# A change to a kernel

A Trainium2 kernel in raw Bass. Each change is traced through the code before it is run; then its result is given, and at the end why.

## The inputs

From the reference program:

~~~python
D_MODEL = 1024
BATCH = 1
SEQ = 512
DEPTH = 2
DEC_BATCH = 8
DEC_SEQ = 4
PAST_LEN = 4096
PAGE_SIZE = 128
N_EVEN = (DEPTH + 1) // 2
N_ODD = DEPTH // 2
N_VMIX = max(N_ODD - 1, 0)
MIX_A = D_MODEL // 2
H_A = 4
DV_A = MIX_A // H_A
DK_A = DV_A // 2
KA_DIM = H_A * DK_A
GK_RANK = 16
GK_NORM = 16.0
MIX_B = D_MODEL - MIX_A
H_B = 4
DV_B = MIX_B // H_B
N_B = 128
KB_DIM = H_B * N_B
SPLIT_SIZES = (KA_DIM, KA_DIM, MIX_A, MIX_A, GK_RANK, KB_DIM, KB_DIM, MIX_B, MIX_B)
IN_EVEN = sum(SPLIT_SIZES)
CHUNK = 64
LB_FLOOR = 1e-20
N_C = 64
H_C = D_MODEL // N_C
D_DECAY_LORA = 64
D_AAA_LORA = 64
D_MV_LORA = 32
D_GATE_LORA = 128
FFN_DIM = -(-8 * D_MODEL // (3 * 256)) * 256
PLE_DIM = 256
RMS_EPS = 1e-6
GN_EPS = 64e-5
kernel_name = 'gla_hgrn2_rwkv7_hybrid_step'
~~~

The reference program's inputs, by name, type and shape:

~~~text
x_prompt: float32 [1, 512, 1024]
x_sample: float32 [8, 4, 1024]
p_prompt: float32 [2, 1, 512, 256]
p_sample: float32 [2, 8, 4, 256]
state_gla: float32 [1, 8, 4, 64, 128]
state_hgrn: float32 [1, 8, 4, 128, 128]
state_rwkv: float32 [1, 8, 16, 64, 64]
state_shift: float32 [1, 8, 1024]
norm_mix: float32 [2, 1024]
norm_ffn: float32 [2, 1024]
norm_ple: float32 [2, 1024]
norm_final: float32 [1024]
w_in_even: float32 [1, 1024, 3600]
w_gk2: float32 [1, 16, 256]
b_gk: float32 [1, 256]
gla_norm: float32 [1, 128]
hgrn_gamma: float32 [1, 512]
hgrn_norm: float32 [1, 128]
w_out_even: float32 [1, 1024, 1024]
rw_mu: float32 [1, 6, 1024]
rw_wr: float32 [1, 1024, 1024]
rw_wk: float32 [1, 1024, 1024]
rw_wv: float32 [1, 1024, 1024]
rw_wo: float32 [1, 1024, 1024]
rw_w0: float32 [1, 1024]
rw_w1: float32 [1, 1024, 64]
rw_w2: float32 [1, 64, 1024]
rw_a0: float32 [1, 1024]
rw_a1: float32 [1, 1024, 64]
rw_a2: float32 [1, 64, 1024]
rw_v0: float32 [0, 1024]
rw_v1: float32 [0, 1024, 32]
rw_v2: float32 [0, 32, 1024]
rw_g1: float32 [1, 1024, 128]
rw_g2: float32 [1, 128, 1024]
rw_kk: float32 [1, 1024]
rw_ka: float32 [1, 1024]
rw_rk: float32 [1, 16, 64]
rw_lnw: float32 [1, 1024]
rw_lnb: float32 [1, 1024]
w_ffn_gate: float32 [2, 1024, 2816]
w_ffn_up: float32 [2, 1024, 2816]
w_ffn_down: float32 [2, 2816, 1024]
w_ple: float32 [2, 256, 1024]
w_ple_gate: float32 [2, 1024, 1024]
~~~

## The kernel

This version passes the check below. Parts that the changes do not touch are left out, as marked.

~~~python
from contextlib import ExitStack
import numpy as np
import concourse.bass as bass
from concourse import mybir
F32 = mybir.dt.float32
F32R = mybir.dt.float32r
ACT = mybir.ActivationFunctionType
ALU = mybir.AluOpType
ds = bass.ds
P = 128
D = 1024
KT = D // P
TP = 512
NB, ST = 8, 4
TS = NB * ST
T = TP + TS
TH = T // 2
FFN = 2816
FT = FFN // P // 2
PLE = 256
RMS_EPS = 1e-6
HA, DKA, HB, NBK, DV = 4, 64, 4, 128, 128
# ... lines 23 to 28 left out
HC, NC = 16, 64
CO = 32
CP = 64
NCP = TP // CP
LEVELSP = 6
GN_EPS = 64e-5
class Signal:
    def __init__(self, sem, name, seen, known):
        self.sem, self.name, self.seen, self.known, self.n = sem, name, seen, known, 0
    def done(self, step):
        self.n += 1
        assert (self.name, step) not in self.seen, (self.name, step)
        self.seen[self.name, step] = self.n
        return self.sem, 1
    def loaded(self, step):
        self.n += 16
        self.seen[self.name, step] = self.n
        return self.sem, 16
    def at(self, step):
        if self.known is not None:
            return self.sem, self.known[self.name, step]
        return self.sem, 1
# ... lines 51 to 53 left out
VCOL = {}
# ... lines 55 to 106 left out
def trunk(nc, a, o, known, seen, stop=99):
    ctx = ExitStack()
    with ctx:
# ... lines 110 to 122 left out
        xh = xs[:, 0:KT * T].rearrange("p (k t) -> p k t", k=KT)
        xl = xs[:, KT * T:2 * KT * T].rearrange("p (k t) -> p k t", k=KT)
        raw = sb("w_raw", [P, 2, FT * P])
# ... lines 126 to 138 left out
        ps = ctx.enter_context(nc.psum_tensor("ps", [P, 8, 512], F32))
        def col(name, i=0):
            half, at, _ = VCOL[name]
            return vec[:, half, at + i:at + i + 1]
        raw_in = [sem("slabA_loaded"), sem("slabB_loaded")]
        head_ok = [sem("slabA_head"), sem("slabB_head")]
        rest_ok = [sem("slabA_rest"), sem("slabB_rest")]
        mm_ok = [sem("productA"), sem("productB")]
        bank_free = [sem("banksA_read"), sem("banksB_read")]
        x_free = sem("input_tile_read")
        def W(name, layer):
            return a[name][layer]
        w_in = W("w_in_even", 0)
        stages = {}
        order = []
        def stage(name, n, units):
            stages[name] = (n, units)
            order.append(name)
        X = (xh, xl)
        for name, n in (("f_b", 2), ("gk", 1), ("k_a", 1), ("q_a", 1), ("q_b", 2), ("v_a", 2), ("i_b", 2), ("g_a", 2),
                        ("g_b", 2)):
            if name == "gk":
                stage("gk", 1, [(w_in, EVEN_IN["gk"], 0, 0, KT, X)])
                continue
            stage(name, n, [(w_in, EVEN_IN[name], 256, 0, KT, X), (w_in, EVEN_IN[name] + 128, 256, 0, KT, X)])
        stage("w_out", 4, [(W("w_out_even", 0), 0, 256, 0, KT, X), (W("w_out_even", 0), 128, 256, 0, KT, X)])
# ... lines 165 to 169 left out
        plew = nc.alloc_sbuf_tensor_at("ple_weight_split", [P, 2, PLE // P, D], F32R, offset=base + 4 * PLEW)
        plew_raw = nc.alloc_sbuf_tensor_at("ple_weight_raw", [P, PLE // P, D], F32, offset=base + 4 * 24000)
        def tail_stages(i):
            for half in range(2):
                c = half * FT * P
                stage(f"up{i}{half}", FT, [(W("w_ffn_gate", i), c, 128, 0, KT, X), (W("w_ffn_up", i), c, 128, 0, KT, X)])
                stage(f"down{i}{half}", 4, [(W("w_ffn_down", i), 0, 256, c, FT, (hid[:, 0], hid[:, 1])),
# ... lines 177 to 186 stand in the diff
        tail_stages(1)
        used = {}
        ab = [0, 0]
        for name in order:
            used[name] = tuple(ab)
            n, units = stages[name]
            for s in range(len(units)):
# ... lines 194 to 203 left out
        def sp_stage(sp, name, between=None):
            n, units = stages[name]
            def load(i):
                for s, (w, c, step, row, kt, _) in enumerate(units):
                    use = used[name][s] + i
                    if not (isinstance(use, int) and use == 0):
                        sp.wait_ge(rest_ok[s], use)
                    src = w[row:row + kt * P, :].rearrange("(k p) n -> p k n", p=P)
                    sp.dma_start(raw[:, s, 0:kt * P].rearrange("p (k n) -> p k n", k=kt),
                                 src[:, :, ds(i * step + c, P)]).then_inc(raw_in[s], 16)
# ... lines 214 to 221 left out
        def act_head(act, name, s, i):
            use, kt = used[name][s] + i, stages[name][1][s][4]
            act.wait_ge(raw_in[s], 16 * use + 16)
            act.wait_ge(mm_ok[s], use)
            act.activation(wh[:, s, 0:kt * P], raw[:, s, 0:kt * P], ACT.Copy).then_inc(head_ok[s], 1)
        def dve_rest(dve, name, s, i):
            use, kt = used[name][s] + i, stages[name][1][s][4]
            dve.wait_ge(head_ok[s], use + 1)
            dve.tensor_tensor(wl[:, s, 0:kt * P], raw[:, s, 0:kt * P], wh[:, s, 0:kt * P].bitcast(F32),
                              ALU.subtract).then_inc(rest_ok[s], 1)
        def ahead(split, eng, name, s, i, last):
            if not last:
                split(eng, name, s, i + 1)
                return
            at = order.index(name) + 1
            while at < len(order) and len(stages[order[at]][1]) <= s:
                at += 1
            if at < len(order):
                split(eng, order[at], s, 0)
        def token_halves(name):
            return (slice(0, TP // 2), slice(TP // 2, T)) if name == "rw_v" else (slice(0, TH), slice(TH, T))
        def unit_products(pe, name, i, s, ready=None, freed=False, between=None):
            _, _, _, _, kt, (uh, ul) = stages[name][1][s]
            use = used[name][s] + i
            pe.wait_ge(head_ok[s], use + 1)
            pe.wait_ge(rest_ok[s], use + 1)
            pe.wait_ge(bank_free[s], use)
            for k in range(kt):
                if ready is not None:
                    ready(pe, k)
                for w, x, first in ((wh, uh, True), (wh, ul, False), (wl, uh, False)):
                    for h, half in enumerate(token_halves(name)):
                        mm = pe.matmul(ps[:, 2 * s + h, 0:half.stop - half.start], w[:, s, k * P:(k + 1) * P],
                                       x[:, k, half], start=first and k == 0, stop=k == kt - 1 and w is wl)
                if freed and k < kt - 1:
                    mm.then_inc(x_free, 1)
# ... lines 258 to 263 stand in the diff
                for s in range(len(units)):
                    unit_products(pe, name, i, s, freed=freed and last and s == len(units) - 1)
            first = 0
            if ready is not None:
                for s in range(len(units)):
                    unit_products(pe, name, 0, s, ready if s == 0 else None, freed and n == 1,
                                  between if s == 0 else None)
                first = 1
            each(pe, n, name, products, first)
        def out2(s):
            return ps[:, 2 * s:2 * s + 2, 0:TH]
        def two(ap):
            return ap.rearrange("p (h t) -> p h t", h=2)
# ... lines 277 to 357 left out
        def act_embed(act):
# ... lines 359 to 368 left out
            for rows, at in pieces:
                act.activation(token_rs[rows, at], token_rs[rows, at], ACT.Ln, bias=eps[rows, 0:1],
                               scale=1.0 / D).then_inc(*E0.act.done(f"ln{at.start}"))
# ... lines 372 to 600 left out
        def pe_even_in(pe):
            for u, (name, i, s, last) in enumerate(even_units):
                between = (lambda: value_rows(pe, u - 1)) if u - 1 in value_tile else None
# ... lines 604 to 1032 left out
        def act_chunks(act):
# ... lines 1034 to 1073 left out
            for first in (0, 4):
                for h in range(first, first + 4):
                    act.wait_ge(*E5.pe.at(f"m{h}"))
                    act.activation(factor[:, h, :], ps[:, 3 + 4 * (h % 2), 0:TP], ACT.Ln, bias=eps_rms,
                                   scale=1.0 / DV).then_inc(*E5.act.done(f"m{h}"))
# ... lines 1079 to 1084 left out
        def dve_chunks(dve):
            for c in range(NCE):
                for kt in range(KTILES):
                    src = ps[:, kv_bank(c, kt), (kt % 4) * DV:(kt % 4 + 1) * DV]
# ... lines 1089 to 1257 left out
        def tail_of(i):
            S = Section(f"ple_in{i}")
            last = [(bank_free[s], used[f"up{i}0"][s]) for s in range(2)]
# ... lines 1261 to 1347 left out
            tiles = [(j, j // 2, j % 2) for j in range(8)]
            def pe_ple(pe):
                for j, it, s in tiles:
                    unit_products(pe, name, it, s, tile_ready(norm_p) if j == 0 else None,
                                  between=(lambda: pe_mean(pe, norm_p)) if j == 0 else None)
# ... lines 1353 to 1402 left out
        F = Section("final")
# ... lines 1404 to 1416 left out
        def act_final(act):
            gained(act, KT - 1)
            act.wait_ge(*F.pe.at("mean"))
            for rows, at in ((slice(0, P), slice(0, 4)), (slice(0, TS), slice(4, 5))):
                act.activation(norm_y.rs[rows, at], ps[rows, 7, at], ACT.Ln, bias=eps[rows, 0:1],
                               scale=1.0 / D).then_inc(*F.act.done(f"ln{at.start}"))
# ... lines 1423 to 1489 left out
        DECAY = float(np.exp(-0.5))
        O0 = Section("odd_mix")
        O1 = Section("odd_proj")
# ... lines 1493 to 1495 left out
        a_of = lambda t: tiles_k[:, t, 0:T]
        r_of = lambda t: tiles_k[:, t, T:2 * T]
        rows_p = tiles_k[:, :, 0:2 * TP]
        keys_p = lambda t, b: tiles_k[:, t, 0:2 * TP].rearrange("p (n s t) -> p n s t", n=NCP, s=2)[:, :, b ^ t % 2, :]
        keys_s = lambda t, b: tiles_k[:, t, 2 * TP + b * TS:2 * TP + (b + 1) * TS]
        qrF = mix[:, 8704:17408].rearrange("p (i s t) -> p i s t", i=KT, s=2)
        by64 = lambda ap: ap.rearrange("p (n t) -> p n t", t=CP)
        dx = cols(17408, KT, T)
# ... lines 1504 to 1506 left out
        xn = cols(21760, KT, T)
# ... lines 1508 to 1510 left out
        ymix = cols(SC0, 2, T)
        t1, t2, e1, e2 = (cols(SC0 + (2 + i) * T, T) for i in range(4))
        gs = cols(SC0 + 6 * T, T)
        omka = mix[:, SC0 + 7 * T:SC0 + 7 * T + KT]
# ... lines 1515 to 1519 left out
        wc = raw[:, :, D + TH:D + TH + 96].rearrange("p s (i n) -> p s i n", i=4)
        down_x, down_dx = ([r_of(at + k // 4)[:, k % 4 * P:(k % 4 + 1) * P] for k in range(KT)] for at in (6, 4))
        low2 = [nc.alloc_sbuf_tensor_at(f"odd_low_rank_{k}", [P, 3 * P], F32, offset=at + 4 * (D + FT * P * slot))
# ... lines 1523 to 1527 left out
        s16 = tab[0:HC, 0:T]
# ... lines 1529 to 1532 left out
        hsel = tab[:, 928:1056].rearrange("p (k h) -> p k h", k=KT)
        batO = tab[:, 1056:1064]
        lvP = odd_levels[:, :].rearrange("p (l t) -> p l t", l=LEVELSP)
        def pool_low(pool):
            for i in range(2):
                pool.wait_ge(mm_ok[i], used["ple0"][i])
            pool.dma_start(tab[:, 0:1064], a["odd_tables"]).then_inc(*O0.dma.loaded("tab"))
            pool.dma_start(odd_levels[:, :], a["odd_levels"]).then_inc(*O0.dma.loaded("levels"))
            for m, name in enumerate(("rw_w1", "rw_a1")):
                for k in (0, 4):
                    at = r_of(6 + k // 4)[:, 0:4 * P].rearrange("p (k n) -> p k n", k=4)
                    pool.dma_start(at[:, :, 64 * m:64 * m + 64], a[name][0][k * P:(k + 4) * P, :].rearrange(
                        "(k p) n -> p k n", p=P)).then_inc(*O0.dma.loaded(f"{name}{k}"))
            for k in range(3):
                at = slice(3 * P * k, min(3 * P * (k + 1), D))
                for r, name in ((slice(0, 64), "rw_w2"), (slice(64, P), "rw_a2")):
                    pool.dma_start(low2[k][r, 0:at.stop - at.start], a[name][0][:, at]).then_inc(
                        *O0.dma.loaded("all" if k == 2 and name == "rw_a2" else f"{name}{k}"))
            pool.wait_ge(*O0.dma.at("all"))
            for k in range(KT):
                for m, at in ((0, 1), (1, 4)):
                    side = slice(64 * m, 64 * m + 64)
                    pool.tensor_scalar(down_dx[k][:, side], down_x[k][:, side], col("rw_mu", 8 * at + k), None,
                                       ALU.mult).then_inc(*O0.pool.done(f"down{k}{m}"))
        low_tiles = {2: ((2, 0), (4, 1), (6, 2)), 3: ((1, 3), (3, 4), (5, 5)), 4: ((1, 6), (4, 7))}
        t_of = lambda i: (t1, t2, e1, e2)[i % 4]
        def pe_r(pe):
            for s in range(2):
                pe.wait_ge(head_ok[s], used["rw_r"][s] + 1)
                pe.wait_ge(rest_ok[s], used["rw_r"][s] + 1)
                pe.wait_ge(bank_free[s], used["rw_r"][s])
            pe.wait_ge(*O0.dma.at("all"))
            pe.wait_ge(*O0.pool.at(f"down{KT - 1}1"))
            for q in range(KT + 4):
                if q < KT:
                    pe.wait_ge(*O0.dve.at(f"dx{q}"))
                    for w, x in ((down_x, xn), (down_dx, dx)):
                        for h in range(2):
                            mm = pe.matmul(ps[:, 4 + h, 0:TH], w[q], x[:, q, h * TH:(h + 1) * TH],
                                           start=q == 0 and w is down_x, stop=q == KT - 1 and w is down_dx)
                    if q == KT - 1:
                        mm.then_inc(*O0.pe.done("low"))
                if 1 <= q < KT + 1:
                    pe.wait_ge(*O1.dve.at(f"rw_rl{q - 1}"))
                for s, k in ((0, q - 1), (1, q - 4)):
                    if 0 <= k < KT:
# ... lines 1579 to 1586 stand in the diff
                for h, tokens in enumerate(token_halves(name)):
                    mm = pe.matmul(ps[:, 2 * s + h, 0:tokens.stop - tokens.start], w[:, s, k * P:(k + 1) * P], x[:, k, tokens],
                                   start=first and k == 0, stop=k == kt - 1 and w is wl)
            return mm
        def low_rank(u):
            def up(pe, k):
                for at, i in low_tiles.get(u, ()):
                    if at == k:
                        if i == 0:
                            pe.wait_ge(*O0.act.at("la"))
                            pe.wait_ge(*O0.dve.at("omka"))
                            pe.transpose(ps[0:72, 7, 0:P], shT[:, 0:72], ident[:, :]).then_inc(*O0.pe.done("shift"))
                        for b, r, name in ((4, slice(0, 64), "w2"), (6, slice(64, P), "a2")):
                            if i > 0:
                                pe.wait_ge(*O0.act.at(f"{name[0]}{i - 1}"))
                            elif name == "a2":
                                pe.wait_ge(*O0.dve.at("shift"))
                            for h in range(2):
                                mm = pe.matmul(ps[:, b + h, 0:TH], low2[i // 3][r, i % 3 * P:(i % 3 + 1) * P],
                                               low[r, h * TH:(h + 1) * TH], start=True, stop=True)
                            mm.then_inc(*O0.pe.done(f"{name}{i}"))
            return up
        def act_r(act):
            x_head(act, "rw_r")
            for u in range(KT):
# ... lines 1612 to 1614 left out
                act.wait_ge(mm_ok[s], used["rw_r"][s] + i + 1)
# ... lines 1616 to 1618 left out
                act.activation(two(r_of(u)), out2(s), ACT.Copy).then_inc(bank_free[s], 1)
                if u == 0:
                    act.wait_ge(*O0.pe.at("low"))
                    act.activation(two(low[0:64, :]), ps[0:64, 4:6, 0:TH], ACT.Tanh).then_inc(*O0.act.done("lw"))
                    act.activation(two(low[64:P, :]), ps[64:P, 4:6, 0:TH], ACT.Copy).then_inc(*O0.act.done("la"))
                for _, k in low_tiles.get(u + 1, ()):
                    act.wait_ge(*O0.pe.at(f"w2{k}"))
                    if k >= 4:
                        act.wait_ge(*O1.dve.at(f"mid{k - 4}"))
                    act.activation(two(t_of(k)), ps[:, 4:6, 0:TH], ACT.Sigmoid, bias=col("rw_w0", k)).then_inc(
                        *O0.act.done(f"w{k}"))
                    act.wait_ge(*O0.pe.at(f"a2{k}"))
                    act.activation(two(a_of(k)), ps[:, 6:8, 0:TH], ACT.Sigmoid, bias=col("rw_a0", k)).then_inc(
# ... lines 1632 to 1639 left out
        def shifted(dve, k):
            dve.wait_ge(*norm_o.s.dve.at(f"y{k}"))
            last = vec[:, 1, VCOL["state_shift"][1]:VCOL["state_shift"][1] + 64].rearrange("p (b k) -> p k b", k=KT)
# ... lines 1643 to 1647 left out
            dve.tensor_tensor(d4[:, :, 0], last[:, k, :], x4[:, :, 0], ALU.subtract).then_inc(*O0.dve.done(f"dx{k}"))
        def dve_r(dve):
            dve.wait_ge(*norm_o.s.act.at("rstd"))
            normal(dve, 0)
            for k in range(KT):
# ... lines 1653 to 1657 left out
                dve.wait_ge(*O0.dve.at(f"dx{k}"))
                mixed(dve, "rw_r", k)
            x_rest(dve, "rw_r", KT - 1)
            for u in range(KT):
# ... lines 1662 to 1664 left out
                dve.wait_ge(mm_ok[s], used["rw_r"][s] + i + 1)
                ahead(dve_rest, dve, "rw_r", s, i, u >= KT - 2)
                if u == 0:
# ... lines 1668 to 1670 left out
                    dve.tensor_scalar(omka, vec[:, 1, VCOL["rw_ka"][1]:VCOL["rw_ka"][1] + KT], -1.0, 1.0, ALU.mult,
                                      ALU.add).then_inc(*O0.dve.done("omka"))
                if u == 1:
                    dve.wait_ge(*O0.pe.at("shift"))
                    dve.tensor_copy(lioS, ps[0:72, 7, 0:P]).then_inc(*O0.dve.done("shift"))
                for _, k in low_tiles.get(u, ()):
                    decay_sums(dve, k)
        def decay_sums(dve, k):
            dve.wait_ge(*O0.act.at(f"w{k}"))
            dve.tensor_tensor_scan(qrF[:, k, 1, :], resetO, t_of(k), 0.0, ALU.mult, ALU.add).then_inc(*O0.dve.done(f"b{k}"))
            dve.wait_ge(*O0.dve.at(f"b{k}"))
            dve.tensor_tensor(qrF[:, k, 0, :], qrF[:, k, 1, :], t_of(k), ALU.subtract)
            first = qrF[:, k, :, 0:TP].rearrange("p s (n h t) -> p s n h t", h=2, t=CO)[:, :, :, 0, :]
            middle = wc[:, k // 4, k % 4, 0:NCP]
            dve.tensor_copy(middle, first[:, 1, :, CO - 1]).then_inc(*O1.dve.done(f"half{k}"))
            dve.wait_ge(*O1.dve.at(f"half{k}"))
            dve.tensor_tensor(first, first, middle.unsqueeze(1).unsqueeze(3).to_broadcast([P, 2, NCP, CO]),
                              ALU.subtract).then_inc(*O1.dve.done(f"mid{k}"))
        lioS = r_of(KT - 1)[0:72, 0:P]
        def pool_shift(pool):
            pool.wait_ge(*O0.dve.at("shift"))
            pool.dma_start(o["shift_prompt"].rearrange("i b (k c) -> (i b k) c", c=P), lioS[0:KT, :]).then_inc(out_sem, 16)
# ... lines 1693 to 1699 stand in the diff
            if k >= 3:
                dve.wait_ge(*O1.dve.at(f"{name}l{k - 3}"))
            elif name != seq[0]:
                dve.wait_ge(*O1.dve.at(f"{seq[seq.index(name) - 1]}l{KT - 1}"))
            dve.scalar_tensor_tensor(out=slots_of(name)[k % 3], in0=two(dx[:, k, :]),
                                     scalar=col("rw_mu", 8 * mixes[name] + k), in1=two(xn[:, k, :]), op0=ALU.mult,
                                     op1=ALU.add).then_inc(*O1.dve.done(f"{name}y{k}"))
        def dve_x(dve, name):
            for k in range(3):
                mixed(dve, name, k)
            for k in range(KT):
                x_rest(dve, name, k)
                if k + 3 < KT:
                    mixed(dve, name, k + 3)
        def x_rest(dve, name, k):
            dve.wait_ge(*O1.act.at(f"{name}h{k}"))
# ... lines 1716 to 1730 stand in the diff
            return ready
        def units_of(name):
            n, units = stages[name]
            return [(i, s, len(units) * i + s, i == n - 1) for i in range(n) for s in range(len(units))]
        def plain(eng_split, name):
            def run(eng):
                for i, s, t, last in units_of(name):
# ... lines 1738 to 1801 stand in the diff
            pe.matmul(ps[:, 4 + t % 3, :], spread_n[:, t * P:(t + 1) * P], n16[:, 0:TP], start=True, stop=True).then_inc(
                *O1.pe.done(f"sp{t}"))
        def pool_spread(pool):
            pool.wait_ge(*O1.dve.at(f"end{KT - 1}"))
            pool.wait_ge(*O1.act.at(f"k0{KT - 1}"))
# ... lines 1807 to 1870 stand in the diff
                ahead(dve_rest, dve, "rw_v", s, i, last)
                if t == 0:
                    dve.wait_ge(*O1.dve.at(f"rw_vl{KT - 1}"))
                dve.tensor_copy(v_of(t).rearrange("p (h k) t -> p h k t", h=2), ps[:, 2 * s:2 * s + 2, 0:TP // 2].rearrange(
                    "p h (k t) -> p h k t", k=4))
                dve.tensor_copy(v_sample[:, t, :], ps[:, 2 * s + 1, TP // 2:T - TP // 2]).then_inc(bank_free[s], 1)
                if t >= 2:
# ... lines 1878 to 1882 left out
            dve.tensor_tensor(qrF[:, :, 0, TP:T], qrF[:, :, 0, TP:T], tails, ALU.mult)
            ends = tiles_k[:, :, 2 * TP + TS:2 * TP + 2 * TS]
            dve.tensor_tensor(ends, ends, tails, ALU.mult).then_inc(*O1.dve.done("nrm"))
        def normed(dve, t):
            dve.wait_ge(*O1.pe.at(f"sp{t}"))
            dve.tensor_tensor(qrF[:, t, 0, 0:TP], qrF[:, t, 0, 0:TP], ps[:, 4 + t % 3, :], ALU.mult)
            dve.tensor_tensor(keys_p(t, 1), keys_p(t, 1), by64(ps[:, 4 + t % 3, :]), ALU.mult).then_inc(*O1.dve.done(f"nm{t}"))
        odd_parts = [
# ... lines 1891 to 1897 stand in the diff
        tile_heads = [(i, p, c) for i in range(KT // 2) for p in range(2) for c in range(2)]
        places = [(i, p, g) for i in range(4) for p in range(2) for g in range(2)]
        places2 = [(i, p) for i in range(4) for p in range(2)]
        id32 = mix[:, SC0 + 3072:SC0 + 3072 + CO]
        id64 = mix[:, SC0 + 3104:SC0 + 3104 + CP]
        g2, spread = quad[:, 0:D], quad[0:HC, D:2 * D]
        free = mix[:, 21760:24320]
# ... lines 1905 to 2056 left out
        def act_stream(act, m):
            par = m % 2
            for kind, x in parts_of(m):
# ... lines 2060 to 2065 left out
                if "act" in readers(m, kind, x):
                    act.wait_ge(*O2.pe.at(name))
                    if kind == "st":
                        dst, src = hs[:, :, :, x, :], ps[:, bank_of(m, 0), :].rearrange("p (i b v) -> p i b v", i=4, b=2)
                    elif m == SAMPLE and kind == "P":
                        dst, src = pps[0][:, 0:P], ps[:, bank_of(m, 0), 0:P]
                    elif m == SAMPLE and kind == "vt":
                        dst, src = vu_sample, ps[:, bank_of(m, 0), :].rearrange("p (i g v) -> p i g v", i=4, g=2)
                    elif m == SAMPLE:
                        dst, src = kb_sample.rearrange("p i b c -> p i (b c)"), ps[:, bank_of(m, 0), :].rearrange(
                            "p (i c) -> p i c", i=KT // 2)
                    elif kind == "vt":
                        dst, src = values_in(m, 0)
                    elif kind == "kt":
                        dst = rows_p[:, :, P * m:P * m + P].rearrange("p (b t) x -> p b t x", b=2)
                        src = both(m, 512).rearrange("p b (t x) -> p b t x", t=4)
                    else:
                        dst = (aTs if kind == "aT" else pps)[par].rearrange("p (c x) -> p c x", c=2)
                        src = both(m, 256)
# ... lines 2085 to 2094 left out
        def scores_to(eng, p):
            for g in range(2):
                r = 64 * p + 32 * g
                dst = aTs[0][r:r + 32, 0:P].rearrange("p (n t) -> p n t", t=CO)
                src = sc_sample[64 * p + 32:64 * p + 64, g, :, 0:CO]
# ... lines 2100 to 2124 left out
        def dve_stream(dve, m):
# ... lines 2126 to 2134 left out
            for kind, x in parts_of(m):
# ... lines 2136 to 2141 left out
                if "dve" in readers(m, kind, x):
# ... lines 2143 to 2182 left out
                    else:
                        dst, src = values_in(m, 1)
# ... lines 2185 to 2290 left out
        def act_chunk(act, n, go_on):
# ... lines 2292 to 2300 left out
            src = ps[half(0) if n < SAMPLE else slice(32, 64), 2:4, 256:512].rearrange("p g (i v) -> p g i v", i=4)
# ... lines 2302 to 2310 left out
        def dve_chunk(dve, n, go_on):
# ... lines 2312 to 2315 left out
            src = ps[half(1) if n < SAMPLE else slice(96, 128), 2:4, 256:512].rearrange("p g (i v) -> p g i v", i=4)
# ... lines 2317 to 2346 left out
        def pe_state_rows(pe, b):
# ... lines 2348 to 2351 left out
            for i in range(KT):
                src = hs[:, i // 2, i % 2, b, :] if b < NB else hst[:, i, :]
# ... lines 2354 to 2652 left out
    for _ in range(2):
# ... lines 2654 to 2667 left out
~~~

## The check

Each version is built for the chip and then run in the instruction-level simulator with its race detector on. The run must end, and the outputs must be finite and agree with the reference within bounds. A version can fail by a data race, a semaphore race, a deadlock, NaN or inf, wrong values, a read of memory that it has not written, or a refusal by the build. The simulator fills memory that was never written with NaN and refuses most reads of bytes that still belong to an earlier tile.

## Change 1, to the kernel above

~~~diff
--- before.py
+++ after.py
@@ -177,10 +177,7 @@
                                             (W("w_ffn_down", i), 128, 256, c, FT, (hid[:, 0], hid[:, 1]))])
             stage(f"ple{i}", 4, [(W("w_ple_gate", i), 0, 256, 0, KT, X), (W("w_ple_gate", i), 128, 256, 0, KT, X)])
         tail_stages(0)
-        for name in ("r", "k", "g1", "v"):
-            if name == "g1":
-                stage("rw_g1", 1, [(W("rw_g1", 0), 0, 0, 0, KT, X)])
-                continue
+        for name in ("r", "k", "v"):
             w = W(f"rw_w{name}", 0)
             stage(f"rw_{name}", 4, [(w, 0, 256, 0, KT, X), (w, 128, 256, 0, KT, X)])
         stage("rw_o", 4, [(W("rw_wo", 0), 0, 256, 0, KT, X), (W("rw_wo", 0), 128, 256, 0, KT, X)])
@@ -258,6 +255,22 @@
                 if between is not None and k == kt // 2:
                     between()
             mm.then_inc(mm_ok[s], 1)
+        PAIR_LAG = 4
+        def last_pair(pe, name, between):
+            n = stages[name][0]
+            for q in range(KT + PAIR_LAG):
+                for s, k in ((0, q), (1, q - PAIR_LAG)):
+                    if k == 0:
+                        pe.wait_ge(head_ok[s], used[name][s] + n)
+                        pe.wait_ge(rest_ok[s], used[name][s] + n)
+                        pe.wait_ge(bank_free[s], used[name][s] + n - 1)
+                    if 0 <= k < KT:
+                        mm = tile_products(pe, name, s, k)
+                        if k == KT - 1:
+                            mm.then_inc(mm_ok[s], 1)
+                        elif s == 1:
+                            mm.then_inc(x_free, 1)
+                between(q)
         def pe_stage(pe, name, ready=None, freed=False, between=None):
             n, units = stages[name]
             def products(i, last):
@@ -1579,8 +1592,9 @@
                         mm = tile_products(pe, "rw_r", s, k)
                         if k == KT - 1:
                             mm.then_inc(mm_ok[s], 1)
-            for u in range(2, KT):
-                unit_products(pe, "rw_r", u // 2, u % 2, low_rank(u), u == KT - 1)
+            for u in range(2, KT - 2):
+                unit_products(pe, "rw_r", u // 2, u % 2, low_rank(u))
+            last_pair(pe, "rw_r", lambda q: None)
         def tile_products(pe, name, s, k):
             _, _, _, _, kt, (uh, ul) = stages[name][1][s]
             for w, x, first in ((wh, uh, True), (wh, ul, False), (wl, uh, False)):
@@ -1693,7 +1707,7 @@
             pool.dma_start(o["shift_sample"].rearrange("i b (k c) -> (i b k) c", c=P), lioS[KT:72, :]).then_inc(
                 out_sem, 16)
         mixes = {"rw_r": 0, "rw_k": 2, "rw_g1": 5, "rw_v": 3}
-        seq = ["rw_r", "rw_k", "rw_g1", "rw_v"]
+        seq = ["rw_r", "rw_k", "rw_v"]
         def slots_of(name):
             return two(ymix[:, 1, :]), raw[:, :, D:D + TH], two(ymix[:, 0, :]) if seq.index(name) < 2 else two(resetO)
         def mixed(dve, name, k):
@@ -1716,15 +1730,16 @@
             dve.tensor_tensor(two(xl[:, k, :]), slots_of(name)[k % 3], two(xh[:, k, :].bitcast(F32)),
                               ALU.subtract).then_inc(*O1.dve.done(f"{name}l{k}"))
         def act_x(act, name):
-            at = seq.index(name)
             for k in range(KT):
-                if k < KT - 1:
-                    act.wait_ge(x_free, (KT - 1) * (at - 1) + k + 1)
-                else:
-                    for s in range(2):
-                        act.wait_ge(mm_ok[s], used[name][s])
-                act.wait_ge(*O1.dve.at(f"{name}y{k}"))
-                act.activation(two(xh[:, k, :]), slots_of(name)[k % 3], ACT.Copy).then_inc(*O1.act.done(f"{name}h{k}"))
+                act_x_tile(act, name, k)
+        def act_x_tile(act, name, k):
+            if k < KT - 1:
+                act.wait_ge(x_free, (KT - 1) * (seq.index(name) - 1) + k + 1)
+            else:
+                for s in range(2):
+                    act.wait_ge(mm_ok[s], used[name][s])
+            act.wait_ge(*(v_mixed_by(k) if name == "rw_v" else O1.dve).at(f"{name}y{k}"))
+            act.activation(two(xh[:, k, :]), slots_of(name)[k % 3], ACT.Copy).then_inc(*O1.act.done(f"{name}h{k}"))
         def x_ready(name):
             def ready(pe, k):
                 pe.wait_ge(*O1.dve.at(f"{name}l{k}"))
@@ -1738,64 +1753,127 @@
                     eng.wait_ge(mm_ok[s], used[name][s] + i + 1)
                     ahead(eng_split, eng, name, s, i, last)
             return run
+        late_bufs = [xn[:, k, :] for k in range(3)]
+        def bufs(t):
+            return (e1, t1, t2) if t < KT - 1 else late_bufs
+        def v_mixed_by(k):
+            return O1.dve
+        def key_factor(act, t):
+            if t == KT - 1:
+                act.wait_ge(*O1.dve.at(f"rw_vl{KT - 1}"))
+            act.activation(bufs(t)[2], a_of(t), ACT.Identity, scale=col("rw_ka", t), bias=omka[:, t:t + 1]).then_inc(
+                *O1.act.done(f"f{t}"))
+        def key_squares(act, t, s):
+            sq, raw_k, _ = bufs(t)
+            if 0 < t < KT - 1:
+                act.wait_ge(*O1.pe.at(f"nn{t - 1}"))
+            act.activation(two(sq), out2(s), ACT.Square, scale=col("rw_kk", t)).then_inc(*O1.act.done(f"sq{t}"))
+            if 0 < t < KT - 1:
+                act.wait_ge(*O1.dve.at(f"end{t - 1}"))
+            act.activation(two(raw_k), out2(s), ACT.Copy, scale=col("rw_kk", t)).then_inc(*O1.act.done(f"k{t}"))
+        def key_decays(act, t):
+            act.wait_ge(*O1.dve.at(f"mid{t if t else KT - 1}"))
+            if t == 0:
+                act.activation(wc[:, :, :, 0:NCP], wc[:, :, :, 0:NCP], ACT.Exp, scale=-DECAY).then_inc(*O1.act.done("halves"))
+            if t > 0:
+                act.wait_ge(*O1.dve.at(f"end{t - 1}"))
+            act.activation(e2, qrF[:, t, 1, :], ACT.Exp, scale=DECAY).then_inc(*O1.act.done(f"e2{t}"))
+            act.activation(qrF[:, t, 1, :], qrF[:, t, 1, :], ACT.Exp, scale=-DECAY)
+            act.activation(qrF[:, t, 0, :], qrF[:, t, 0, :], ACT.Exp, scale=-DECAY).then_inc(*O1.act.done(f"e{t}"))
+        def keys_out(act, t):
+            scaled_k = bufs(t)[2]
+            act.wait_ge(*O1.dve.at(f"be{t}"))
+            act.activation(keys_p(t, 0), by64(scaled_k[:, 0:TP]), ACT.Copy)
+            act.activation(keys_s(t, 0), scaled_k[:, TP:T], ACT.Copy).then_inc(*O1.act.done(f"k0{t}"))
         def act_k(act):
-            for i, s, t, last in units_of("rw_k"):
-                if t == KT - 1:
-                    act_x(act, "rw_g1")
+            key_factor(act, 0)
+            for i, s, t, last in units_of("rw_k")[:KT - 2]:
                 act.wait_ge(mm_ok[s], used["rw_k"][s] + i + 1)
                 ahead(act_head, act, "rw_k", s, i, last)
-                if t == KT - 1:
-                    act_g1(act)
-                    act_x(act, "rw_v")
-                if t > 0:
-                    act.wait_ge(*O1.pe.at(f"nn{t - 1}"))
-                act.activation(two(e1), out2(s), ACT.Square, scale=col("rw_kk", t)).then_inc(*O1.act.done(f"sq{t}"))
-                if t > 0:
-                    act.wait_ge(*O1.dve.at(f"end{t - 1}"))
-                act.activation(two(t1), out2(s), ACT.Copy, scale=col("rw_kk", t)).then_inc(*O1.act.done(f"k{t}"))
-                act.wait_ge(*O1.dve.at(f"mid{t if t else KT - 1}"))
-                if t == 0:
-                    act.activation(wc[:, :, :, 0:NCP], wc[:, :, :, 0:NCP], ACT.Exp, scale=-DECAY).then_inc(*O1.act.done("halves"))
-                act.activation(e2, qrF[:, t, 1, :], ACT.Exp, scale=DECAY).then_inc(*O1.act.done(f"e2{t}"))
-                act.activation(qrF[:, t, 1, :], qrF[:, t, 1, :], ACT.Exp, scale=-DECAY)
-                act.activation(qrF[:, t, 0, :], qrF[:, t, 0, :], ACT.Exp, scale=-DECAY).then_inc(*O1.act.done(f"e{t}"))
-                act.wait_ge(*O1.dve.at(f"be{t}"))
-                act.activation(keys_p(t, 0), by64(t2[:, 0:TP]), ACT.Copy)
-                act.activation(keys_s(t, 0), t2[:, TP:T], ACT.Copy).then_inc(*O1.act.done(f"k0{t}"))
+                key_squares(act, t, s)
+                key_decays(act, t)
+                keys_out(act, t)
+                key_factor(act, t + 1)
+            for k in range(4):
+                act_x_tile(act, "rw_v", k)
+            act.wait_ge(mm_ok[0], used["rw_k"][0] + 4)
+            ahead(act_head, act, "rw_k", 0, 3, True)
+            for k in range(4, KT):
+                act_x_tile(act, "rw_v", k)
+            key_squares(act, KT - 2, 0)
+            act.wait_ge(mm_ok[1], used["rw_k"][1] + 4)
+            ahead(act_head, act, "rw_k", 1, 3, True)
+            key_factor(act, KT - 1)
+            key_squares(act, KT - 1, 1)
+            key_decays(act, KT - 2)
+            keys_out(act, KT - 2)
+            key_decays(act, KT - 1)
+            keys_out(act, KT - 1)
+            act.wait_ge(*O1.pe.at(f"g1{KT - 1}"))
+            act.activation(two(gs), ps[:, 6:8, 0:TH], ACT.Sigmoid).then_inc(*O1.act.done("gs"))
         def act_v(act):
             for i, s, t, last in units_of("rw_v"):
                 act.wait_ge(mm_ok[s], used["rw_v"][s] + i + 1)
                 ahead(act_head, act, "rw_v", s, i, last)
-                if t == 1:
+                if t == 2:
                     act.wait_ge(*O1.dve.at("n16"))
                     act.activation(n16, n16, ACT.Ln, scale=float(2.0 ** 17)).then_inc(*O1.act.done("ln"))
                     act.wait_ge(*O1.act.at("ln"))
                     act.activation(n16, n16, ACT.Exp, scale=-0.5, bias=bias17[0:HC]).then_inc(*O1.act.done("rs"))
+        g1_after = {0: (0,), 1: (1, 2), 2: (3,), 3: (4, 5), 4: (6,), 5: (7,)}
         def pe_k(pe):
-            for i, s, t, last in units_of("rw_k"):
-                unit_products(pe, "rw_k", i, s, x_ready("rw_k") if t == 0 else None, t == KT - 1)
+            for i, s, t, last in units_of("rw_k")[:KT - 2]:
+                unit_products(pe, "rw_k", i, s, x_ready("rw_k") if t == 0 else None)
                 if t == 0:
                     pe.wait_ge(*O0.act.at(f"a{KT - 1}"))
                 else:
                     k_sums(pe, t - 1)
-            pe_stage(pe, "rw_g1", x_ready("rw_g1"), freed=True)
+                for j in g1_after[t]:
+                    gate_products(pe, j)
+            last_pair(pe, "rw_k", lambda q: k_sums(pe, KT - 3) if q == 6 else None)
             unit_products(pe, "rw_v", 0, 0, x_ready("rw_v"))
+            k_sums(pe, KT - 2)
+            unit_products(pe, "rw_v", 0, 1)
             k_sums(pe, KT - 1)
-            for i, s, t, last in units_of("rw_v")[1:]:
+            for i, s, t, last in units_of("rw_v")[2:]:
                 unit_products(pe, "rw_v", i, s)
-                if t >= 2:
-                    spread_norm(pe, t - 2)
-            for t in range(KT - 2, KT):
-                spread_norm(pe, t)
+                for j in spread_after.get(t, ()):
+                    spread_norm(pe, j)
             for t in range(KT):
                 mm = pe.matmul(ps[:, 7, t * TS:(t + 1) * TS], spread_n[:, t * P:(t + 1) * P], n16[:, TP:T],
                                start=t == 0, stop=t == KT - 1, skip_group_check=True)
             mm.then_inc(*O1.pe.done("sps"))
+        spread_after = {3: (0,), 4: (1, 2), 5: (3, 4), 6: (5, 6), 7: (7,)}
+        gate_slots = two(ymix[:, 1, :]), raw[:, :, D:D + TH]
+        def gate_products(pe, j):
+            pe.wait_ge(*O1.dma.at("g12"))
+            pe.wait_ge(*O1.pool.at(f"gy{j}"))
+            for h in range(2):
+                mm = pe.matmul(ps[:, 6 + h, 0:TH], low2[j // 3][:, j % 3 * P:(j % 3 + 1) * P], gate_slots[j % 2][:, h, :],
+                               start=j == 0, stop=j == KT - 1)
+            mm.then_inc(*O1.pe.done(f"g1{j}"))
+        def mixed_on_pool(pool, slot, mu, k, done):
+            pool.scalar_tensor_tensor(out=slot, in0=two(dx[:, k, :]), scalar=col("rw_mu", 8 * mu + k), in1=two(xn[:, k, :]),
+                                      op0=ALU.mult, op1=ALU.add).then_inc(*O1.pool.done(done))
+        def pool_k(pool):
+            pool.wait_ge(*O0.pe.at(f"a2{KT - 1}"))
+            for j in range(3):
+                n = min(3, KT - 3 * j)
+                pool.dma_start(low2[j][:, 0:n * P].rearrange("p (k n) -> p k n", k=n),
+                               a["rw_g1"][0][3 * j * P:(3 * j + n) * P, :].rearrange("(k p) n -> p k n", p=P)).then_inc(
+                    *O1.dma.loaded(f"g1{j}"))
+            pool.wait_ge(*O1.dve.at(f"rw_kl{KT - 1}"))
+            for j in range(KT):
+                if j >= 2:
+                    pool.wait_ge(*O1.pe.at(f"g1{j - 2}"))
+                mixed_on_pool(pool, gate_slots[j % 2], mixes["rw_g1"], j, f"gy{j}")
         n16 = e1[0:HC, :]
         spread_n = mix[0:HC, SC0 + 2 * T:SC0 + 2 * T + D]
         def spread_norm(pe, t):
             if t == 0:
                 pe.wait_ge(*O1.act.at("rs"))
+                pe.wait_ge(*O1.dve.at("s16"))
+                pe.wait_ge(*O1.act.at("gs"))
                 pe.wait_ge(*O1.dma.at("spread"))
             if t >= 3:
                 pe.wait_ge(*O1.dve.at(f"nm{t - 3}"))
@@ -1807,64 +1885,75 @@
             pool.dma_start(spread_n, a["key_spread"]).then_inc(*O1.dma.loaded("spread"))
         def k_sums(pe, t):
             pe.wait_ge(*O1.act.at(f"sq{t}"))
-            for h in range(2):
-                mm = pe.matmul(ps[0:HC, 4 + h, 0:TH], hsel[:, t, :], e1[:, h * TH:(h + 1) * TH], start=t == 0,
+            pe.wait_ge(*O1.dve.at(f"s{t}"))
+            for j, (src, h) in enumerate(((bufs(t)[0], 0), (bufs(t)[0], 1), (t2s, 0), (t2s, 1))):
+                mm = pe.matmul(ps[32 * j:32 * j + HC, 4, 0:TH], hsel[:, t, :], src[:, h * TH:(h + 1) * TH], start=t == 0,
                                stop=t == KT - 1)
             mm.then_inc(*O1.pe.done(f"nn{t}"))
-            pe.wait_ge(*O1.dve.at(f"s{t}"))
-            for h in range(2):
-                mm = pe.matmul(ps[0:HC, 6 + h, 0:TH], hsel[:, t, :], t2s[:, h * TH:(h + 1) * TH], start=t == 0,
-                               stop=t == KT - 1)
-            mm.then_inc(*O1.pe.done(f"s{t}"))
         t2s = ymix[:, 0, :]
+        def key_product(dve, s, t):
+            _, _, scaled_k = bufs(t)
+            dve.wait_ge(*O1.act.at(f"f{t}"))
+            dve.wait_ge(*O1.act.at(f"k{t}"))
+            dve.tensor_tensor(two(scaled_k), two(scaled_k), out2(s), ALU.mult).then_inc(*O1.dve.done(f"kp{t}"))
+            dve.wait_ge(*O1.dve.at(f"kp{t}"))
+            dve.sem_inc(bank_free[s], 1)
+        def key_tile(dve, t):
+            _, raw_k, scaled_k = bufs(t)
+            if t > 0:
+                dve.wait_ge(*O1.pe.at(f"nn{t - 1}"))
+            dve.scalar_tensor_tensor(out=t2s, in0=scaled_k, scalar=col("rw_rk", t), in1=r_of(t), op0=ALU.mult,
+                                     op1=ALU.mult).then_inc(*O1.dve.done(f"s{t}"))
+            dve.wait_ge(*O1.act.at(f"e{t}"))
+            grown = qrF[:, t, 1, :]
+            dve.tensor_copy(wc[:, t // 4, t % 4, 8:16], by64(grown[:, 0:TP])[:, :, CP - 1])
+            dve.tensor_copy(wc[:, t // 4, t % 4, 16:24], grown[:, TP:T].rearrange("p (b t) -> p b t", t=ST)[:, :, ST - 1]
+                            ).then_inc(*O1.dve.done(f"wc{t}"))
+            dve.wait_ge(*O1.dve.at(f"s{t}"))
+            dve.tensor_tensor(scaled_k, scaled_k, e2, ALU.mult).then_inc(*O1.dve.done(f"k0{t}"))
+            dve.wait_ge(*O1.dve.at(f"wc{t}"))
+            dve.tensor_tensor(grown, r_of(t), grown, ALU.mult)
+            dve.wait_ge(*O1.dve.at(f"k0{t}"))
+            dve.tensor_tensor(e2, a_of(t), e2, ALU.mult).then_inc(*O1.dve.done(f"be{t}"))
+            dve.tensor_tensor(qrF[:, t, 0, :], raw_k, qrF[:, t, 0, :], ALU.mult)
+            dve.wait_ge(*O1.dve.at(f"be{t}"))
+            dve.tensor_tensor(keys_p(t, 1), by64(raw_k[:, 0:TP]), by64(e2[:, 0:TP]), ALU.mult)
+            dve.tensor_tensor(keys_s(t, 1), raw_k[:, TP:T], e2[:, TP:T], ALU.mult).then_inc(*O1.dve.done(f"end{t}"))
+        def v_tiles(dve, tiles):
+            for k in tiles:
+                if k == 0:
+                    dve.wait_ge(*O1.pe.at(f"g1{KT - 1}"))
+                    for j in range(3):
+                        mixed(dve, "rw_v", j)
+                x_rest(dve, "rw_v", k)
+                if k + 3 < KT:
+                    mixed(dve, "rw_v", k + 3)
         def dve_k(dve):
-            for i, s, t, last in units_of("rw_k"):
-                if t == KT - 1:
-                    dve_x(dve, "rw_g1")
+            for i, s, t, last in units_of("rw_k")[:KT - 2]:
                 dve.wait_ge(mm_ok[s], used["rw_k"][s] + i + 1)
                 ahead(dve_rest, dve, "rw_k", s, i, last)
-                if t == KT - 1:
-                    plain(dve_rest, "rw_g1")(dve)
-                    dve_x(dve, "rw_v")
-                if t > 0:
-                    dve.wait_ge(*O1.act.at(f"k0{t - 1}"))
-                dve.tensor_scalar(t2, a_of(t), col("rw_ka", t), omka[:, t:t + 1], ALU.mult,
-                                  ALU.add).then_inc(*O1.dve.done(f"f{t}"))
-                dve.wait_ge(*O1.dve.at(f"f{t}"))
-                dve.wait_ge(*O1.act.at(f"k{t}"))
-                dve.tensor_tensor(two(t2), two(t2), out2(s), ALU.mult).then_inc(*O1.dve.done(f"kp{t}"))
-                dve.wait_ge(*O1.dve.at(f"kp{t}"))
-                dve.sem_inc(bank_free[s], 1)
-                if t > 0:
-                    dve.wait_ge(*O1.pe.at(f"s{t - 1}"))
-                dve.scalar_tensor_tensor(out=t2s, in0=t2, scalar=col("rw_rk", t), in1=r_of(t), op0=ALU.mult,
-                                         op1=ALU.mult).then_inc(*O1.dve.done(f"s{t}"))
-                dve.wait_ge(*O1.act.at(f"e{t}"))
-                grown = qrF[:, t, 1, :]
-                dve.tensor_copy(wc[:, t // 4, t % 4, 8:16], by64(grown[:, 0:TP])[:, :, CP - 1])
-                dve.tensor_copy(wc[:, t // 4, t % 4, 16:24], grown[:, TP:T].rearrange("p (b t) -> p b t", t=ST)[:, :, ST - 1]
-                                ).then_inc(*O1.dve.done(f"wc{t}"))
-                dve.wait_ge(*O1.dve.at(f"s{t}"))
-                dve.tensor_tensor(t2, t2, e2, ALU.mult).then_inc(*O1.dve.done(f"k0{t}"))
-                dve.wait_ge(*O1.dve.at(f"wc{t}"))
-                dve.tensor_tensor(grown, r_of(t), grown, ALU.mult)
-                dve.wait_ge(*O1.dve.at(f"k0{t}"))
-                dve.tensor_tensor(e2, a_of(t), e2, ALU.mult).then_inc(*O1.dve.done(f"be{t}"))
-                dve.tensor_tensor(qrF[:, t, 0, :], t1, qrF[:, t, 0, :], ALU.mult)
-                dve.wait_ge(*O1.dve.at(f"be{t}"))
-                dve.tensor_tensor(keys_p(t, 1), by64(t1[:, 0:TP]), by64(e2[:, 0:TP]), ALU.mult)
-                dve.tensor_tensor(keys_s(t, 1), t1[:, TP:T], e2[:, TP:T], ALU.mult).then_inc(*O1.dve.done(f"end{t}"))
+                key_product(dve, s, t)
+                key_tile(dve, t)
+            v_tiles(dve, range(4))
+            dve.wait_ge(mm_ok[0], used["rw_k"][0] + 4)
+            ahead(dve_rest, dve, "rw_k", 0, 3, True)
+            v_tiles(dve, range(4, KT))
+            key_product(dve, 0, KT - 2)
+            dve.wait_ge(mm_ok[1], used["rw_k"][1] + 4)
+            ahead(dve_rest, dve, "rw_k", 1, 3, True)
+            key_product(dve, 1, KT - 1)
+            key_tile(dve, KT - 2)
+            key_tile(dve, KT - 1)
             dve.wait_ge(*O1.act.at("halves"))
             later = wc[:, :, :, NCP:2 * NCP - 1]
             dve.tensor_tensor(later, later, wc[:, :, :, 1:NCP], ALU.mult).then_inc(*O1.dve.done("decays"))
-            dve.wait_ge(*O1.pe.at(f"s{KT - 1}"))
-            dve.tensor_scalar(two(n16), ps[0:HC, 4:6, 0:TH], 1e-24, None, ALU.max).then_inc(*O1.dve.done("n16"))
-            dve.tensor_copy(two(s16), ps[0:HC, 6:8, 0:TH]).then_inc(*O1.dve.done("s16"))
-        def act_g1(act):
-            for i, s, t, last in units_of("rw_g1"):
-                act.wait_ge(mm_ok[s], used["rw_g1"][s] + i + 1)
-                ahead(act_head, act, "rw_g1", s, i, last)
-                act.activation(two(gs), out2(s), ACT.Sigmoid).then_inc(bank_free[s], 1)
+            dve.wait_ge(*O1.pe.at(f"nn{KT - 1}"))
+            for h in range(2):
+                mm = dve.tensor_scalar(n16[:, h * TH:(h + 1) * TH], ps[32 * h:32 * h + HC, 4, 0:TH], 1e-24, None, ALU.max)
+            mm.then_inc(*O1.dve.done("n16"))
+            for h in range(2):
+                mm = dve.tensor_copy(s16[:, h * TH:(h + 1) * TH], ps[64 + 32 * h:64 + 32 * h + HC, 4, 0:TH])
+            mm.then_inc(*O1.dve.done("s16"))
         def dve_v(dve):
             for i, s, t, last in units_of("rw_v"):
                 dve.wait_ge(mm_ok[s], used["rw_v"][s] + i + 1)
@@ -1891,7 +1980,7 @@
             dict(gpsimd=pool_low),
             dict(tensor=lambda e: pe_norm(e, norm_o), scalar=lambda e: act_norm(e, norm_o)),
             dict(tensor=pe_r, scalar=act_r, vector=dve_r, gpsimd=pool_shift),
-            dict(tensor=pe_k, scalar=act_k, vector=dve_k),
+            dict(tensor=pe_k, scalar=act_k, vector=dve_k, gpsimd=pool_k),
             dict(scalar=act_v, vector=dve_v, gpsimd=pool_spread),
         ]
         SAMPLE = NCP
~~~

### Trace

1. Hunks in order.
- Stage list: `rw_g1` leaves the slab pipeline, so one unit on s=0 goes and the `used` counts shift.
- New `last_pair`: slabs 0 and 1 interleaved, lag 4; touches `head_ok`, `rest_ok`, `bank_free`, `mm_ok`, `x_free`.
- `pe_r`: u=2..5 as units, u=6,7 as `last_pair`.
- `seq` loses `rw_g1`.
- `act_x` is split into `act_x_tile`.
- Key phase: helpers, `late_bufs` in `xn[:, 0:3]`, factor moved from DVE to ACT, gate products in banks 6,7, `pool_k`, `g1` weights into `low2`, sums packed in bank 4 at partitions 0/32/64/96, new spread schedule, `gs` from banks 6:8.
- `odd_parts` gains `gpsimd=pool_k`.

2. `last_pair` counts. The final unit i=n-1 has use = used+n-1. `unit_products` would wait head/rest ≥ used+n and bank_free ≥ used+n-1; the new waits are the same. Trips: q=0..3 only s=0; q=4 s=0,k=4 and s=1,k=0; q=7 s=0,k=7 gives `mm_ok[0]`; q=11 s=1,k=7 gives `mm_ok[1]`. `x_free` rises for s=1, k=0..6: seven increments, as `freed` gave. The s=0 use of tile k is four q earlier on the same in-order PE, so the count truly frees `xh[:, k]`.

3. `x_free` targets. `seq.index("rw_k")`=1 gives 1..7 and `rw_v`=2 gives 8..14. The pair of `rw_r` supplies 7 and that of `rw_k` 7 more. Tile 7 waits both `mm_ok` at `used[name][s]`. Counts agree.

4. Slots. `rw_k` (index 1) uses ymix1, raw tail, ymix0; `rw_v` (index 2) uses ymix1, raw tail, resetO. Does Pool overwrite a live slot? It waits `rw_kl{KT-1}`, after DVE's last read, and each l waits ACT's h. For j≥2 it waits `g1{j-2}`, the PE reader. DVE's `rw_v` mixing waits `g1{KT-1}` at k=0. `t2s` is ymix0, which neither gate nor `rw_v` uses. Closed.

5. Weights. `low2` tiles are 3P wide; n is 3,3,2, so 8 tiles. The DMAs wait `a2{KT-1}`, the last PE read of `low2` (w2 of the same tile is earlier in PE order). PE waits `g12`, 48, the sum of three DMAs, hence full completion of all. Spread reaches 64; its issue follows `end7`, which follows DVE's wait on `g17`, so it cannot fill the 48.

6. Gate banks. At t=0 PE waits `a{KT-1}` before gate 0: ACT's last read of banks 6,7 is done. Products j: t=0→0, 1→1,2, 2→3, 3→4,5, 4→6, 5→7. Only j=0 starts, j=7 stops, and `k_sums` now uses only bank 4, so nothing clears the group's bits. Shapes: [128,128] weights by 272 columns, within a bank. Pool operands are all SBUF; a GpSimd ban exists only for PSUM. Pool `scalar_tensor_tensor` with an AP scalar is new on that engine; the Trainium skill does not say it is illegal there.

7. Packed sums. Outputs `ps[32*j:32*j+16, 4, 0:272]`, j=0..3, 1088 bytes of a 2048-byte bank. Four `start` matmuls at t=0 in one bank: do they clear each other? The skill's PSUM page gives the zero region as bank × quadrants written, so the four groups are independent; column tiles at 0/32/64/96 are legal starts on the TensorE page. Readers take 0,32 for n16 and 64,96 for s16, matching j order (squares halves, then t2s halves). One increment `nn{t}` on the last matmul covers all, as matmuls finish in order. Each tensor read has one PSUM input.

8. Key loop, t=0..5. `key_factor(0)` writes t2 on ACT: is `decay_sums(5)` still reading t2? The `rw_k` tiles make ACT wait `rw_ky{k}`. The call place of the `rw_k` mixing is left out; the same dependence guards e1 (k=6, decayed later on DVE), which ACT also writes at t=0. A DVE count past k=6's read also covers k=5's, so t2 asks nothing more than e1. For `key_factor(t+1)`, ACT waited `be{t}` in `keys_out`; DVE's s and k0 reads of t2 precede be. `a_of(t)` is ACT-written, and PE's waits on a0..a7 return to ACT through mm_ok or x_free. `keys_p` overwrites a_of/r_of only after be.

9. Tail, checking for a cycle. After t=5 heads for both i=3 units exist (split at t=4,5), and bank_free comes from `key_product` 4 and 5. The pair runs; at q=6 `k_sums(5)` needs sq5 and s5, already issued. `x_free` 8..11 arises at q=4..7; ACT does tiles 0..3, DVE answers l0..l3 and mixes up to 6. `mm_ok[0]` comes at q=7, both split `rw_v` slab 0, then tiles 4..7 follow with q=8..11. `rw_v` unit 0 on PE needs `bank_free[0]` from `key_product(0,6)`, which needs k6; `key_squares(6)` needs nn5 and end5, done. Then `key_product(1,7)` needs f7 (after `rw_vl7`) and k7, neither needing nn6. `key_tile(6)` gives s6, PE gives nn6, `key_tile(7)` gives s7, nn7 follows. ACT alternates decays and outputs 6 then 7 in DVE's order. No cycle.

10. `late_bufs` in xn tiles 0..2. Former readers, the last on each engine: PE low products, Pool gate mixes, DVE `rw_v` mixes. `key_factor(7)` waits `rw_vl7`, after DVE's `g17`, after gy7. Closed. Later overwriters: `free = mix[:, 21760:24320]` covers these columns, but its users are left out, as is `v_of`; nothing printed shows an early write there. e1 becomes n16 after nn7; spread lands in t1/t2 after end7 and k07.

11. Spread. `spread_norm(0)` waits rs, s16, gs: bank 4 readers and the bank 6,7 reader finished. Schedule: after unit 3→0; 4→1,2; 5→3,4; 6→5,6; 7→7. If DVE norms t-2 after unit t (those lines are left out), trip t=3 waits sp1, issued after unit 4, whose bank_free was incremented at DVE t=2 before normed(0). Unit 5 needs t=3's increment, which precedes normed(1). sp4 needs nm1, sp6 needs nm3 from trip 5, sp7 needs nm4 from trip 6; each is supplied. The n16 Ln at ACT t=2 precedes sp0 after unit 3, and DVE wrote n16 before `dve_v`. No stall. `sps` in bank 7 is after gs.

12. PSUM shared readers. ACT Square/Copy and DVE's product read the same out2(s), but DVE waits `k{t}`, after both. Around tiles 6/7 DVE reads banks 0,1 while ACT reads 2,3. Then `bank_free` is incremented after `kp{t}`. No collision.

13. Weighing. No definite fault appears. Riskiest new access: ACT's write of `xn[:, 2, :]`, closed by `act.wait_ge(*O1.dve.at(f"rw_vl{KT - 1}"))` with DVE's `g1{KT - 1}` wait. Residual risks are the builder's view of the Pool instruction and of four quadrant groups in one bank, and left-out users of xn. The forecast is a pass.

Verdict before the run: it passes the check (chance of passing: 72 in 100).

### Result

The version was refused by the build.

~~~text
ValueError: I-17744: Engine Pool is invalid for TensorScalarPtr instruction. Must be DVE. A scalar_tensor_tensor runs only on the Vector engine (DVE), and the compiler refuses the program. Use nc.vector.scalar_tensor_tensor
  line 2721, in trunk: @block.gpsimd
  line 2725, in _: part["gpsimd"](pool)
  line 1869, in pool_k: mixed_on_pool(pool, gate_slots[j % 2], mixes["rw_g1"], j, f"gy{j}")
  line 1856, in mixed_on_pool: pool.scalar_tensor_tensor(out=slot, in0=two(dx[:, k, :]), scalar=col("rw_mu", 8 * mu + k), in1=two(xn[:, k, :]),
~~~

## Trying a fix

The build refuses `pool.scalar_tensor_tensor` in `mixed_on_pool`, reached from `pool_k`: the two-operation form, named TensorScalarPtr in I-17744, must run on DVE. Step 6 saw the instruction as new on Pool and step 13 left it a residual risk. The change set it off by moving the gate mix from DVE's `mixed` to Pool. A repair must form dx*mu + xn in the slot from Pool instructions. The kernel's `pool_low` already builds a Pool `tensor_scalar` with a `col` operand and ALU.mult; a `tensor_tensor` add can follow. The add reads the product, so it needs a wait between them, under its own step name because `done` asserts uniqueness. Moving the mix to DVE would undo the change's purpose. No other printed Pool compute instruction uses this form.

~~~diff
--- before.py
+++ after.py
@@ -1854,6 +1854,8 @@
             mm.then_inc(*O1.pe.done(f"g1{j}"))
         def mixed_on_pool(pool, slot, mu, k, done):
-            pool.scalar_tensor_tensor(out=slot, in0=two(dx[:, k, :]), scalar=col("rw_mu", 8 * mu + k), in1=two(xn[:, k, :]),
-                                      op0=ALU.mult, op1=ALU.add).then_inc(*O1.pool.done(done))
+            pool.tensor_scalar(slot, two(dx[:, k, :]), col("rw_mu", 8 * mu + k), None,
+                               ALU.mult).then_inc(*O1.pool.done(f"{done}_scaled"))
+            pool.wait_ge(*O1.pool.at(f"{done}_scaled"))
+            pool.tensor_tensor(slot, slot, two(xn[:, k, :]), ALU.add).then_inc(*O1.pool.done(done))
         def pool_k(pool):
             pool.wait_ge(*O0.pe.at(f"a2{KT - 1}"))
~~~

Both replacements are Pool work on SBUF. Each tile now raises the Pool signal twice, so `gy{j}` resolves to 2j+2 and PE still waits for the finished sum. The product writes the slot only after the existing `g1{j-2}` or `rw_kl7` wait, so slot reuse stays closed. The remaining weight lies on faults the early refusal hid: four sum groups in bank 4, the reuse of xn, and users of these buffers in left-out lines. Chance of passing: 73 in 100.

The patched version failed with a data race.

~~~text
RaceCondition: Single-core race (core 0)
WRITE(mix) without proper synchronization with prior op READ(mix) which is Activation instruction #442, but this WRITE is only synchronized with Activation instructions through #441.
Prior Instruction I-13794 : ACT Activation wait:S[odd_proj_dve]>=53 out=[dt.float32@mix_set:[[30016, 128], [128, 8], [1, 64]]] in=[dt.float32@mix_set+27744:[[30016, 128], [1, 512]], 0, 1, 0] func=ActivationFunctionType.Copy 
Current Instruction I-13796 : ACT Activation out=[dt.float32@mix_set+27744:[[30016, 128], [1, 544]]] in=[dt.float32@mix_set+1088:[[30016, 128], [1, 544]], dt.float32@mix_set+29921:[[30016, 128], [1, 1]], dt.float32@vectors_set+137:[[256, 128], [1, 1]], 0] func=ActivationFunctionType.Identity  update:S[odd_proj_act]++1
~~~

### A second try, on top of the first

The build refusal is gone, so the first cause and patch held; a race that it hid now shows. With T = 544, `omka` at 29921 - 1 = SC0+7T gives SC0 = 26112, so 27744 is SC0+3T, `t2`. I-13794 is `keys_p(0, 0)` copying 512 columns of `t2`; I-13796 reads `a_of(1)` at 1088 and is `key_factor(act, 1)` overwriting all 544. ACT had waited only for `be0`, before both copies. Before the change DVE wrote the factor after waiting `k0{t-1}`; the move to ACT lost that wait, and step 8 counted only DVE's reads. The repair must restore it for t = 1 to 6, where `t2` is reused. At t = 7 the factor goes to `xn[:, 2, :]`, and `k06` is raised later in ACT's own order, so waiting there would hang.

~~~diff
--- before.py
+++ after.py
@@ -1760,4 +1760,6 @@
             return O1.dve
         def key_factor(act, t):
+            if 0 < t < KT - 1:
+                act.wait_ge(*O1.act.at(f"k0{t - 1}"))
             if t == KT - 1:
                 act.wait_ge(*O1.dve.at(f"rw_vl{KT - 1}"))
~~~

`k0{t-1}` rides on `keys_s`, the second copy, and ACT completes in order, so the wait covers both reads of `t2`. Its increment is already issued when the wait comes, so no cycle arises, and later ACT increments follow the wait. The other ACT rewrites, e1, t1 and e2, wait `nn` or `end`. The remaining risk is later: the xn buffers, bank 4 groups and left-out readers. Chance of passing: 77 in 100.

The patched version passed the check.

The pass confirms the Pool split and the restored wait together; it ran in the simulator, not on a chip. The first run, with the split alone, had got past the build. The patched version cures both faults. Gate mixing stays on Pool and the key factor on ACT. It gives up the single-instruction mix: each gate tile takes two Pool instructions and a wait. For t = 1 to 6, ACT's factor also waits for its own copies. No other printed place is shown to need either mend.

## Why change 1 failed

Two rules decide the case. By the builder's message, a `scalar_tensor_tensor` runs only on the Vector engine. In the kernel that passed, this arithmetic stood in `mixed` on DVE, so the engine was the allowed one.

By the first run's race report, sharing an engine did not order ACT's write of `t2` after ACT's earlier read: the write also needed a wait that covers the read. The report speaks of this pair only: in `key_decays` ACT reads `qrF[:, t, 1, :]` for `e2` and overwrites it in the next instruction with no wait, and the version with those lines passes. No run here shows whether a chip would meet the race on `t2`. Before the change the factor was DVE's, behind a wait on ACT's copies.

On a chip. The build refuses this version, so no program exists and nothing reaches a chip.

The trace in hindsight. Step 6 went wrong. It picked out the instruction as "new on that engine" and went on because it knew of no rule against it; step 13 then kept it as a residual risk. Step 6's words that a GpSimd ban exists only for PSUM are false, since the message bans this opcode on Pool with all operands in SBUF. Step 13's finding of no definite fault, and its forecast of a pass, are false with it. The printed code gave a reason for doubt: the earlier printed `scalar_tensor_tensor` calls, in `mixed` and in the old `dve_k`, are both on DVE, while Pool's arithmetic in `pool_low` is a `tensor_scalar`. The prohibition itself is in the message.

Step 8 is also incomplete. It closed `key_factor(t+1)` on `be{t}` by counting DVE's reads of `t2`, but `keys_out` reads `t2` on ACT after that wait. The old `dve_k` line `dve.wait_ge(*O1.act.at(f"k0{t - 1}"))` was a removed line to account for. The first run showed that the checker objects without such a wait, and the patched version puts it back for the tiles that reuse `t2`.

To carry over. When a change moves arithmetic to another engine, check two things. First, check each opcode for that engine, and treat one never used there as open: `scalar_tensor_tensor` is refused on Pool, while the patch's `tensor_scalar` with `ALU.mult` and `tensor_tensor` with `ALU.add`, on SBUF operands, build there. Second, carry over each wait that guarded the old write where the new write still overwrites what the reader waited for reads, and count the readers on the new engine itself.
